# A change to a kernel

A Trainium2 kernel in Tile. Each change is traced through the code before it is run; then its result is given, and at the end why.

## The inputs

From the reference program:

~~~python
D_MODEL = 1024
BATCH = 1
SEQ = 1024
DEPTH = 1
MIX_WIDTH = D_MODEL
ATTN_WIDTH = MIX_WIDTH // 2
POOL_WIDTH = MIX_WIDTH - ATTN_WIDTH
HEAD_DIM = 64
N_HEADS = ATTN_WIDTH // HEAD_DIM
POOL_WINDOWS = (2, 4, 8, 16)
N_POOL_GROUPS = len(POOL_WINDOWS)
POOL_GROUP = POOL_WIDTH // N_POOL_GROUPS
D_FF = 4 * D_MODEL
PLE_DIM = 256
Q_BLOCK = 128
LN_EPS = 1e-5
RMS_EPS = 1e-6
DN_ALPHA = float((2 * DEPTH) ** 0.25)
DN_BETA = float((8 * DEPTH) ** -0.25)
PROJ_WIDTH = 3 * ATTN_WIDTH + POOL_WIDTH
kernel_name = "hymba_stickbreak_pool_deepnorm"
_first_inputs = setup_inputs
_narrow_inputs = setup_inputs
~~~

The reference program's inputs, by name, type and shape:

~~~text
x: float32 [1, 1024, 1024]
p: float32 [1, 1, 1024, 256]
emb_ln_g: float32 [1024]
emb_ln_b: float32 [1024]
w_in: float32 [1, 1024, 2048]
attn_out_g: float32 [1, 512]
w_pool: float32 [1, 4, 128, 128]
pool_scale: float32 [1, 512]
w_out: float32 [1, 1024, 1024]
ln1_g: float32 [1, 1024]
ln1_b: float32 [1, 1024]
w_up: float32 [1, 1024, 4096]
w_down: float32 [1, 4096, 1024]
ln2_g: float32 [1, 1024]
ln2_b: float32 [1, 1024]
w_ple: float32 [1, 256, 1024]
w_ple_gate: float32 [1, 1024, 1024]
ln3_g: float32 [1, 1024]
ln3_b: float32 [1, 1024]
~~~

## The kernel

This version passes the check below.

~~~python
from contextlib import ExitStack
import concourse.bass as bass
import concourse.tile as tile
from concourse import mybir
from concourse.masks import make_identity
from concourse._compat import with_exitstack
F32 = mybir.dt.float32
F32R = mybir.dt.float32r
AF = mybir.ActivationFunctionType
ALU = mybir.AluOpType
AX = mybir.AxisListType
PSUM = bass.MemoryType.PSUM
DRAM = bass.MemoryType.DRAM
P = 128
S = 1024
D = 1024
NT = S // P
NK = D // P
CH = 512
NH = 8
HD = 64
FF = 4096
NF = FF // P
WINDOWS = (2, 4, 8, 16)
PAD = 16
ALPHA = float(2 ** 0.25)
LN_EPS = 1e-5
RMS_EPS = 1e-6
@with_exitstack
def hymba_layer(ctx: ExitStack, tc: tile.TileContext, x, p, emb_g, emb_b, w_in, attn_g, w_pool,
                pool_scale, w_out, ln1_g, ln1_b, w_up, w_down, ln2_g, ln2_b, w_ple, w_gate,
                ln3_g, ln3_b, out):
    nc = tc.nc
    V, A, G, T = nc.vector, nc.scalar, nc.gpsimd, nc.tensor
    x, out, p = x[0], out[0], p[0, 0]
    w_in, w_pool, w_out, w_up, w_down = w_in[0], w_pool[0], w_out[0], w_up[0], w_down[0]
    w_ple, w_gate = w_ple[0], w_gate[0]
    const = ctx.enter_context(tc.tile_pool(name="const", bufs=1))
    small = ctx.enter_context(tc.tile_pool(name="small", bufs=4))
    sb = ctx.enter_context(tc.tile_pool(name="sb", bufs=1))
    pspool = ctx.enter_context(tc.tile_pool(name="ps", bufs=1, space=PSUM))
    dram = ctx.enter_context(tc.tile_pool(name="dram", bufs=1, space=DRAM))
    BUFS = {"X": 16, "K": 13, "V": 4, "ra": 4, "at": 4, "VS": 2, "DG": 1, "wr": 2, "wt": 4}
    def slot(tag, name, dt=F32):
        return sb.tile([P, 1024], dt, name=name, tag=tag, bufs=BUFS[tag])
    def bank(tag, name="bk"):
        return pspool.tile([P, CH], F32, name=name, tag=tag, bufs=2)
    def split(src, h, l, eng=None):
        A.copy(out=h, in_=src)
        (eng or V).tensor_tensor(out=l, in0=src, in1=h.bitcast(F32), op=ALU.subtract)
    def mm3(ps, lh, ll, rh, rl, start, stop):
        T.matmul(ps, lhsT=lh, rhs=rh, start=start, stop=False)
        T.matmul(ps, lhsT=lh, rhs=rl, start=False, stop=False)
        T.matmul(ps, lhsT=ll, rhs=rh, start=False, stop=stop)
    def load(dst, src):
        nc.sync.dma_start(out=dst, in_=src)
    def load_split(src, h, l, shape=None, eng=None):
        raw = slot("wr", "wraw")
        load(raw.rearrange(*shape[:1], **shape[1]) if shape else raw, src)
        split(raw, h, l, eng)
    def load_rows(tag, vec, name):
        t = slot(tag, name)
        load(t, vec.unsqueeze(0).broadcast_to([P, D]))
        return t
    def col_block(w, c0):
        h, l = slot("wt", "wh", F32R), slot("wt", "wl", F32R)
        sh = ("p (k c) -> p k c", dict(c=P))
        load_split(w[:, c0:c0 + P].rearrange("(k p) c -> p k c", p=P), h, l, sh)
        return h.rearrange(sh[0], **sh[1]), l.rearrange(sh[0], **sh[1])
    def layer_norm(src, dst, g, b, tag="", st=None, done=None):
        if st is None:
            st = small.tile([P, 2, 6], F32, name="st", tag="st" + tag)
            for n in range(2):
                V.bn_stats(out=st[:, n, :], in_=src[:, n * CH:(n + 1) * CH])
        mv = small.tile([P, 2], F32, name="mv", tag="mv" + tag)
        V.bn_aggr(out=mv, in_=st)
        var = small.tile([P, 1], F32, name="var", tag="var" + tag)
        V.tensor_scalar_add(out=var, in0=mv[:, 1:2], scalar1=LN_EPS)
        rs = small.tile([P, 1], F32, name="rs", tag="rs" + tag)
        G.tensor_tensor(out=rs, in0=var, in1=mhalf[:, 0:1], op=ALU.pow)
        parts = [slice(0, CH), slice(CH, D)] if done else [slice(0, D)]
        for cs in parts:
            V.scalar_tensor_tensor(out=dst[:, cs], in0=src[:, cs], scalar=mv[:, 0:1],
                                   in1=g[:, cs], op0=ALU.subtract, op1=ALU.mult)
        for cs in parts:
            V.scalar_tensor_tensor(out=dst[:, cs], in0=dst[:, cs], scalar=rs, in1=b[:, cs],
                                   op0=ALU.mult, op1=ALU.add)
            if done:
                done(cs)
    def transposed(src, tags, k0, n):
        tp = bank(tags, "tp")
        for j in range(n):
            T.transpose(tp[:, j * P:(j + 1) * P], src[:, (k0 + j) * P:(k0 + j + 1) * P], ident)
        return tp[:, 0:n * P].rearrange("p (k t) -> p k t", t=P)
    ident = const.tile([P, P], F32, name="ident")
    make_identity(nc, ident)
    mhalf = const.tile([P, 16], F32, name="mhalf")
    V.memset(mhalf, -0.5)
    rc = const.tile([P, 16], F32, name="rc")
    for i in range(16):
        V.memset(rc[:, i:i + 1], 1.0 / (i + 1))
    hm = const.tile([P, 2], F32, name="hm")
    V.memset(hm, 0.0)
    V.memset(hm[0:HD, 0:1], 1.0 / HD)
    V.memset(hm[HD:P, 1:2], 1.0 / HD)
    eps = const.tile([P, 1], F32, name="eps")
    V.memset(eps, RMS_EPS)
    hb = const.tile([2, P], F32, name="hb")
    hp = bank("b6", "hp")
    T.transpose(hp[0:2, 0:P], hm, ident)
    A.activation(out=hb, in_=hp[0:2, 0:P], func=AF.Copy, scale=float(HD))
    osc = const.tile([P, NK], F32, name="osc")
    xspill = dram.tile([NT, P, D], F32, name="xspill")
    xh = [[slot("X", "xh", F32R).rearrange("p (k t) -> p k t", t=CH) for _ in range(4)]
          for _ in range(2)]
    xl = [[slot("X", "xl", F32R).rearrange("p (k t) -> p k t", t=CH) for _ in range(4)]
          for _ in range(2)]
    def x_ap(parts, k, c):
        return parts[c][k // 2][:, k % 2, :]
    g0, b0, wv = None, None, []
    for kk in range(4):
        wv.append((slot("at" if kk < 2 else "ra", "wvh", F32R),
                   slot("at" if kk < 2 else "ra", "wvl", F32R)))
    vraw = [slot("V", f"vraw{j}") for j in range(4)]
    def norm0(i):
        nonlocal g0, b0
        xt = slot("K", "xt")
        load(xt, x[i * P:(i + 1) * P, :])
        if i == 0:
            g0 = load_rows("K", emb_g, "g0")
            b0 = load_rows("K", emb_b, "b0")
            for kk, (h, l) in enumerate(wv):
                load_split(w_in[kk * 256:(kk + 1) * 256, 1024:1536]
                           .rearrange("(k p) c -> p k c", p=P), h, l,
                           ("p (k c) -> p k c", dict(c=CH)), G if kk % 2 else V)
        xn = slot("K", "xn")
        layer_norm(xt, xn, g0, b0)
        load(xspill[i], xn)
        ts = slice(i % 4 * P, (i % 4 + 1) * P)
        for q in range(2):
            tp = transposed(xn, "b4", 4 * q, 4)
            for m in range(2):
                split(tp[:, 2 * m:2 * m + 2, :], xh[i // 4][2 * q + m][:, :, ts],
                      xl[i // 4][2 * q + m][:, :, ts])
    def values(i):
        ts = slice(i % 4 * P, (i % 4 + 1) * P)
        pv = bank("b0", "pv")
        for k in range(NK):
            wh, wl = wv[k // 2]
            cs = slice(k % 2 * CH, (k % 2 + 1) * CH)
            mm3(pv, x_ap(xh, k, i // 4)[:, ts], x_ap(xl, k, i // 4)[:, ts], wh[:, cs], wl[:, cs],
                k == 0, k == NK - 1)
        for j in range(4):
            A.copy(out=vraw[j][:, i * P:(i + 1) * P], in_=pv[:, j * P:(j + 1) * P])
    class Stream:
        def __init__(self):
            self.parts, self.names, self.due, self.rate = [], [], 0.0, 0.0
        def add(self, steps, name=None):
            self.parts.append(steps)
            self.names.append(name)
        def run(self, n):
            while n > 0 and self.parts:
                if next(self.parts[0], None) is None:
                    self.parts.pop(0)
                    self.names.pop(0)
                else:
                    n -= 1
        def share(self, amount):
            self.due += amount * self.rate
            self.run(int(self.due))
            self.due -= int(self.due)
        def until(self, name):
            while name in self.names:
                self.run(1)
        def finish(self):
            self.run(1 << 30)
    fill = Stream()
    rows = [slice(0, HD), slice(HD, P)]
    blocks = []
    for pr in range(4):
        blocks += [pr * P, 512 + pr * P]
    blocks += [1536 + g * P for g in (3, 2, 1, 0)]
    loaded = {}
    def fetch(c0):
        if c0 not in loaded:
            loaded[c0] = col_block(w_in, c0)
    def proj_chunk(c0, c, evacuate):
        fetch(c0)
        wh, wl = loaded[c0]
        pq = bank("b0", "pq")
        for k in range(NK):
            mm3(pq, wh[:, k, :], wl[:, k, :], x_ap(xh, k, c), x_ap(xl, k, c),
                k == 0, k == NK - 1)
            if k == 1 and blocks.index(c0) + 1 < len(blocks):
                fetch(blocks[blocks.index(c0) + 1])
            if k == NK - 1:
                evacuate(slice(c * CH, (c + 1) * CH), pq)
            yield True
    def queries_keys(pr):
        t = {}
        def q_out(cs, pq):
            if "qs" not in t:
                t["qs"] = [slot("K", "qs", F32R) for _ in range(2)]
            for j in range(2):
                r, r2, qs = rows[j], rows[1 - j], t["qs"][j]
                A.copy(out=qs[r, cs], in_=pq[r])
                V.tensor_tensor(out=qs[r2, cs], in0=pq[r], in1=qs.bitcast(F32)[r, cs],
                                op=ALU.subtract)
        def k_out(cs, pq):
            if "kl" not in t:
                t["kl"] = slot("K", "kl", F32R)
                t["kh"] = [slot("K", "kh", F32R) for _ in range(2)]
            for j in range(2):
                r, kh = rows[j], t["kh"][j]
                hf = kh.bitcast(F32)
                A.copy(out=kh[r, cs], in_=pq[r])
                V.tensor_tensor(out=t["kl"][r, cs], in0=pq[r], in1=hf[r, cs], op=ALU.subtract)
                nc.sync.dma_start(out=hf[rows[1 - j], cs], in_=hf[r, cs])
        for c in range(2):
            fill.add(proj_chunk(pr * P, c, q_out))
            fill.add(proj_chunk(512 + pr * P, c, k_out), (pr, c))
        return t
    def head_parts(t, j):
        return t["qs"][j], t["qs"][j][rows[j]], t["kh"][j], t["kl"][rows[j]]
    pspill = dram.tile([NT, P, D], F32, name="pspill")
    def embed_start(half):
        praw = slot("VS", "praw").rearrange("p (i e) -> p i e", e=256)
        load(praw, p[half * CH:(half + 1) * CH, :].rearrange("(i q) e -> q i e", q=P))
        if half == 0:
            for k in range(2):
                pw.append((slot("K", "pwh", F32R), slot("K", "pwl", F32R)))
                load_split(w_ple[k * P:(k + 1) * P, :], *pw[k], eng=G)
        ph, pl = [slot("K", nm, F32R).rearrange("p (k t) -> p k t", t=CH) for nm in ("ph", "pl")]
        for i in range(4):
            ts = slice(i * P, (i + 1) * P)
            split(transposed(praw[:, i, :], "b6", 0, 2), ph[:, :, ts], pl[:, :, ts])
        pt.append((ph, pl))
    def embed(i):
        ts = slice(i % 4 * P, (i % 4 + 1) * P)
        ph, pl = pt[i // 4]
        pe = slot("VS", "pe")
        for c in range(2):
            cs = slice(c * CH, (c + 1) * CH)
            ps = bank("b2", "pe")
            for k in range(2):
                mm3(ps, ph[:, k, ts], pl[:, k, ts], pw[k][0][:, cs], pw[k][1][:, cs],
                    k == 0, k == 1)
            A.copy(out=pe[:, cs], in_=ps)
        load(pspill[i], pe)
    pw, pt = [], []
    heads = {pr: queries_keys(pr) for pr in range(4)}
    norm0(0)
    load(osc[:, 0:4], attn_g[0].rearrange("(k p) -> p k", p=P))
    load(osc[:, 4:8], pool_scale[0].rearrange("(k p) -> p k", p=P))
    for i in range(NT):
        if i + 1 < NT:
            norm0(i + 1)
        if i in (1, 4):
            embed_start(i // 4)
        values(i)
        if i > 0:
            embed(i - 1)
        if i in (4, 6):
            fill.run(8)
    embed(NT - 1)
    fill.until((0, 0))
    diag = slot("DG", "diag")
    V.memset(diag, 0.0)
    V.tensor_copy(out=diag[:, S - P:S], in_=ident)
    oraw = {}
    RATES = (0.37, 0.6)
    def head_values(pr, j):
        vs = slot("VS", "vs", F32R).rearrange("p (t d) -> p t d", d=P)
        vv = vraw[pr].rearrange("p (t d) -> p t d", d=P)[:, :, j * HD:(j + 1) * HD]
        split(vv, vs[:, :, 0:HD], vs[:, :, HD:P])
        return vs
    class Tile:
        def __init__(self, pr, j, t):
            self.pr, self.j, self.t, self.n = pr, j, t, (t + 1) * P
    def weigh(k):
        if k.t == 0:
            k.vs = head_values(k.pr, k.j)
        else:
            k.vs = tiles[tiles.index(k) - 1].vs
        t, n = k.t, k.n
        qs, qh, kh, kl = head_parts(heads[k.pr], k.j)
        if n <= CH:
            ra = slot("ra", "ra")
            rr, aa = ra[:, 0:CH], ra[:, CH:S]
        else:
            rr, aa = slot("ra", "rr"), slot("ra", "aa")
        for c in range(0, n, CH):
            e = min(n, c + CH)
            z = bank("b2", "z")[:, 0:e - c]
            T.matmul(z, lhsT=qs[:, t * P:(t + 1) * P], rhs=kh[:, c:e], start=True, stop=False)
            T.matmul(z, lhsT=qh[:, t * P:(t + 1) * P], rhs=kl[:, c:e], start=False, stop=True)
            A.activation(out=rr[:, c:e], in_=z, func=AF.Sigmoid, scale=-0.125)
            A.activation(out=aa[:, c:e], in_=z, func=AF.Sigmoid, scale=0.125)
        V.tensor_tensor_scan(out=rr[:, 0:n][:, ::-1], data0=rr[:, 0:n][:, ::-1],
                             data1=diag[:, S - n:S][:, ::-1], initial=0.0,
                             op0=ALU.mult, op1=ALU.add)
        V.tensor_tensor(out=aa[:, 0:n - 1], in0=aa[:, 0:n - 1], in1=rr[:, 1:n], op=ALU.mult)
        G.memset(aa[:, n - 1:n], 0.0)
        k.aa = aa
    def turn(k):
        if k.t % 2 == 0:
            k.parts = []
            for c in range(0, k.t + 2, 4):
                k.parts.append([slot("at", nm, F32R).rearrange("p (k t) -> p k t", t=2 * P)
                                for nm in ("ath", "atl")])
        else:
            k.parts = tiles[tiles.index(k) - 1].parts
        us = slice(k.t % 2 * P, (k.t % 2 + 1) * P)
        for c in range(0, k.t + 1, 4):
            m = min(4, k.t + 1 - c)
            tr = transposed(k.aa, "b4", c, m)
            h, l = k.parts[c // 4]
            split(tr, h[:, 0:m, us], l[:, 0:m, us])
    def gather(k):
        o, nb = bank("b6", "o"), k.t + 1
        todo = [(i, 0) for i in range(nb)] + [(i, 1) for i in range(nb)][::-1]
        for n, (i, w) in enumerate(todo):
            s0 = P if i == nb - 1 else 0
            T.matmul(o[:, s0:2 * P], lhsT=k.vs[:, i, :],
                     rhs=k.parts[i // 4][w][:, i % 4, s0:2 * P],
                     start=(n == 0), stop=(n == len(todo) - 1))
        ob = small.tile([HD, 2 * P], F32, name="ob", bufs=2)
        A.copy(out=ob, in_=o[HD:P, 0:2 * P])
        if k.pr not in oraw:
            oraw[k.pr] = slot("K", "oraw")
        V.tensor_tensor(out=oraw[k.pr][rows[k.j], (k.t - 1) * P:(k.t + 1) * P],
                        in0=o[0:HD, 0:2 * P], in1=ob, op=ALU.add)
    def rms_square(pr):
        sq[pr] = slot("ra", "sq")
        A.activation(out=sq[pr], in_=oraw[pr], func=AF.Square)
    def rms_stats(pr):
        ms[pr] = slot("V", "ms")[0:2, :]
        for c in range(2):
            cs = slice(c * CH, (c + 1) * CH)
            pm = bank("b6", "pm")
            T.matmul(pm[0:2, :], lhsT=hm, rhs=sq[pr][:, cs], start=True, stop=True)
            A.activation(out=ms[pr][:, cs], in_=pm[0:2, :], func=AF.Identity, bias=eps[0:2])
        wide = small.tile([P, 16], F32, name="wide", bufs=2)
        for j in range(2):
            nc.sync.dma_start(out=wide[j * HD:(j + 1) * HD], in_=ms[pr][j:j + 1, :])
        G.tensor_tensor(out=wide, in0=wide, in1=mhalf, op=ALU.pow)
        for j in range(2):
            nc.sync.dma_start(out=ms[pr][j:j + 1, :], in_=wide[j * HD:(j + 1) * HD])
    def rms_apply(pr):
        for c in range(2):
            cs = slice(c * CH, (c + 1) * CH)
            pb = bank("b6", "pb")
            T.matmul(pb, lhsT=hb, rhs=ms[pr][:, cs], start=True, stop=True)
            V.scalar_tensor_tensor(out=oraw[pr][:, cs], in0=oraw[pr][:, cs],
                                   scalar=osc[:, pr:pr + 1], in1=pb, op0=ALU.mult, op1=ALU.mult)
    pooled = {}
    def pool_steps(g):
        t = {}
        def u_out(cs, pq):
            if not t:
                t["h"], t["l"] = slot("K", "uh", F32R), slot("K", "ul", F32R)
            split(pq, t["h"][:, cs], t["l"][:, cs])
        return [proj_chunk(1536 + g * P, c, u_out) for c in range(2)] + [pool_group(g, t)]
    def pool_group(g, t):
        uh, ul = t["h"], t["l"]
        w = WINDOWS[g]
        wpr = small.tile([P, P], F32, name="wpr", bufs=1)
        load(wpr, w_pool[g])
        wph = small.tile([P, P], F32R, name="wph", bufs=1)
        wpl = small.tile([P, P], F32R, name="wpl", bufs=1)
        split(wpr, wph, wpl)
        y = slot("K", "y")
        for c in range(2):
            cs = slice(c * CH, (c + 1) * CH)
            pp = bank("b0", "pp")
            mm3(pp, wph, wpl, uh[:, cs], ul[:, cs], True, True)
            A.activation(out=y[:, cs], in_=pp, func=AF.Identity, scale=osc[:, 4 + g:5 + g])
            yield True
        s, n = y, 1
        while n < w:
            s2 = slot("K", "s2")
            G.tensor_tensor(out=s2[:, n:], in0=s[:, n:], in1=s[:, 0:S - n], op=ALU.add)
            A.copy(out=s2[:, 0:n], in_=s[:, 0:n])
            s, n = s2, 2 * n
        d = pooled[g] = slot("V", "pooled")
        V.scalar_tensor_tensor(out=d, in0=s, scalar=1.0 / w, in1=y, op0=ALU.mult,
                               op1=ALU.subtract)
        e = small.tile([P, 16], F32, name="e", bufs=2)
        V.tensor_tensor(out=e[:, 0:w - 1], in0=s[:, 0:w - 1], in1=rc[:, 0:w - 1], op=ALU.mult)
        V.tensor_tensor(out=d[:, 0:w - 1], in0=e[:, 0:w - 1], in1=y[:, 0:w - 1],
                        op=ALU.subtract)
    sq, ms = {}, {}
    tiles = [Tile(pr, j, t) for pr in range(4) for j in range(2) for t in range(NT)]
    groups = [pool_steps(g) for g in (3, 2, 1, 0)]
    for g in range(4):
        fill.add(groups[g][0])
        if g:
            fill.add(groups[g - 1][2])
        fill.add(groups[g][1])
    fill.add(groups[3][2])
    later = {}
    with tc.manual_schedule(engines={mybir.EngineType.PE}):
        for n in range(-2, len(tiles)):
            if n >= 0:
                k = tiles[n]
                turn(k)
            if n + 2 < len(tiles):
                ahead = tiles[min(n + 4, len(tiles) - 1)]
                if ahead.j == 0 and ahead.t % 4 == 0:
                    fill.until((ahead.pr, ahead.t // 4))
                weigh(tiles[n + 2])
            fill.rate = RATES[0] if n < 48 else RATES[1]
            if n < 0:
                fill.run(2)
            else:
                fill.share(k.n / P + 1.5)
                if k.t % 2:
                    gather(k)
                for f, *args in later.pop(n, ()):
                    f(*args)
                if k.j == 1 and k.t == NT - 1:
                    rms_square(k.pr)
                    later.setdefault(n + 2, []).append((rms_stats, k.pr))
                    later.setdefault(n + 8, []).append((rms_apply, k.pr))
        fill.run(4)
        rms_stats(3)
        fill.finish()
        rms_apply(3)
    def up_weights(f):
        h, l = slot("wt", "wh", F32R), slot("wt", "wl", F32R)
        sh = ("p (k c) -> p k c", dict(c=P))
        load_split(w_up[:, f * P:(f + 1) * P].rearrange("(k p) c -> p k c", p=P), h, l, sh, G)
        return h.rearrange(sh[0], **sh[1]), l.rearrange(sh[0], **sh[1])
    mixh, mixl = {}, {}
    NG = NF // 2
    korder = (7, 6, 5, 4, 0, 1, 2, 3)
    def mix(k):
        mixh[k], mixl[k] = slot("X", "mixh", F32R), slot("X", "mixl", F32R)
        split(pooled[k - 4] if k >= 4 else oraw[k], mixh[k], mixl[k])
    g1 = load_rows("VS", ln1_g[0], "g1")
    b1 = load_rows("VS", ln1_b[0], "b1")
    xres = [slot("ra" if i < 4 else "at", f"xres{i}") for i in range(NT)]
    for i in range(NT):
        load(xres[i], xspill[i])
    x1h, x1l = [], []
    tags = iter(["K"] * 13 + ["V"] * 3)
    for c in range(2):
        x1h.append([])
        x1l.append([])
        for q in range(4):
            x1h[c].append(slot(next(tags), "x1h", F32R).rearrange("p (k t) -> p k t", t=CH))
            x1l[c].append(slot(next(tags), "x1l", F32R).rearrange("p (k t) -> p k t", t=CH))
    accs = ("b0", "b2", "b4")
    engines = {"V": V, "G": G}
    takes = ("VVVVVVVV", "VGVGVGVG", "GGGGGGGG")
    for r0 in range(0, NT, 3):
        tiles = range(r0, min(NT, r0 + 3))
        acc = {(i, c): bank(accs[i - r0], "acc") for i in tiles for c in range(2)}
        for n, k in enumerate(korder):
            wh, wl = slot("wt", "wh", F32R), slot("wt", "wl", F32R)
            load_split(w_out[k * P:(k + 1) * P, :], wh, wl, eng=engines[takes[r0 // 3][n]])
            if r0 == 0:
                mix(k)
            for i in tiles:
                ts = slice(i * P, (i + 1) * P)
                for c in range(2):
                    cs = slice(c * CH, (c + 1) * CH)
                    mm3(acc[i, c], mixh[k][:, ts], mixl[k][:, ts], wh[:, cs], wl[:, cs],
                        n == 0, n == NK - 1)
        if r0 + 3 >= NT:
            upw = {(0, f): up_weights(f) for f in range(2)}
        for i in tiles:
            for c in range(2):
                cs = slice(c * CH, (c + 1) * CH)
                V.scalar_tensor_tensor(out=xres[i][:, cs], in0=xres[i][:, cs], scalar=ALPHA,
                                       in1=acc[i, c], op0=ALU.mult, op1=ALU.add)
            layer_norm(xres[i], xres[i], g1, b1)
            ts = slice((i % 4) * P, (i % 4 + 1) * P)
            for q in range(2):
                tp = transposed(xres[i], "b6", 4 * q, 4)
                for m in range(2):
                    split(tp[:, 2 * m:2 * m + 2, :], x1h[i // 4][2 * q + m][:, :, ts],
                          x1l[i // 4][2 * q + m][:, :, ts])
    parts = {}
    for name in ("a11", "a12", "a22", "s1", "s2", "s3", "s4",
                 "b11", "b21", "b22", "t1", "t2", "t3", "t4"):
        t = slot("X", name, F32R)
        parts[name] = t[:, 0:CH], t[:, CH:S]
    value = {}
    for name, tag in (("a1", "X"), ("a2", "X"), ("b1", "V"), ("b2", "DG")):
        t = slot(tag, name)
        value[name] = t
        value[name + "1"], value[name + "2"] = t[:, 0:CH], t[:, CH:S]
    PLAIN = {"a11": "a11", "a12": "s2", "a21": "s1", "a22": "a22",
             "b11": "b11", "b12": "t1", "b22": "t2", "b21": "t4"}
    def part(name, of=None, eng=None):
        split(value[of or name], *parts[name], eng or (V if name[0] in "as" else G))
    def sub(dst, a, b, op=ALU.subtract):
        (V if dst[0] == "a" else G).tensor_tensor(out=value[dst], in0=value[a], in1=value[b],
                                                  op=op)
    def up(g, name):
        c, f = int(name[1]) - 1, int(name[2]) - 1
        if (g, f) not in upw:
            upw[g, f] = up_weights(2 * g + f)
        wh, wl = upw[g, f]
        pu = bank("b0", "pu")
        for k in range(NK):
            mm3(pu, wh[:, k, :], wl[:, k, :], x1h[c][k // 2][:, k % 2, :],
                x1l[c][k // 2][:, k % 2, :], k == 0, k == NK - 1)
        rl = value[name]
        A.activation(out=rl, in_=pu, func=AF.Relu)
        V.tensor_tensor(out=rl, in0=rl, in1=rl, op=ALU.mult)
    def down_weights(g):
        for r in range(2):
            load(value["b%d" % (r + 1)], w_down[(2 * g + r) * P:(2 * g + r + 1) * P, :])
    ORDER = ("a21", "a11", "a22", "a12")
    FIRST = ("a11", "a12", "a21", "a22")
    def operands(n):
        if n == 0:
            part("b11")
            sub("b11", "b12", "b11")
            sub("b12", "b22", "b12")
        if n == 1:
            part("a11")
            sub("a11", "a11", "a21")
            part("t1", "b11")
            sub("b11", "b22", "b11")
            part("t2", "b11")
            sub("b11", "b21", "b11")
        if n == 2:
            part("a22")
            sub("a21", "a21", "a22", ALU.add)
            sub("a22", "a22", "a11")
            part("s2", "a22")
            part("s1", "a21")
            part("s3", "a11")
            part("t4", "b11")
            part("t3", "b12")
        if n == 3:
            part("a12")
            sub("a12", "a12", "a22")
            part("s4", "a12")
            part("b22")
            part("b21")
    def plain_operands(n):
        for name in (("a11", "b11"), ("a12", "b12", "b22"), ("a21", "b21"), ("a22",))[n]:
            part(PLAIN[name], name)
    started = set()
    u2 = [slot("VS", "u2") for _ in range(2)]
    def into(r, t, c, src, eng=None):
        i, cs = 4 * r + t, slice(c * CH, (c + 1) * CH)
        if (i, c) in started:
            (eng or V).tensor_tensor(out=xres[i][:, cs], in0=xres[i][:, cs], in1=src, op=ALU.add)
        else:
            started.add((i, c))
            V.scalar_tensor_tensor(out=xres[i][:, cs], in0=xres[i][:, cs], scalar=ALPHA,
                                   in1=src, op0=ALU.mult, op1=ALU.add)
    def shared(t):
        return u2[t // 2][:, t % 2 * CH:(t % 2 + 1) * CH]
    products = (("a11", "b11", ("u", (0, 0))), ("s2", "t2", ("u",)),
                ("s1", "t1", ((0, 1), (1, 1))), ("a22", "t4", ((1, 0),)),
                ("s3", "t3", ((1, 0), (1, 1))), ("s4", "b22", ((0, 1),)),
                ("a12", "b21", ((0, 0),)))
    turns = [0]
    def down_bank():
        turns[0] += 1
        return bank(("b2", "b4", "b6")[turns[0] % 3], "pd")
    def down(n):
        (a, b, to), t = products[n // 4], n % 4
        (ah, al), (bh, bl), ts = parts[a], parts[b], slice(t * P, (t + 1) * P)
        ps = down_bank()
        mm3(ps, ah[:, ts], al[:, ts], bh, bl, True, True)
        for d in to:
            if d != "u":
                into(d[0], t, d[1], ps)
            elif "u%d" % t not in started:
                started.add("u%d" % t)
                A.copy(out=shared(t), in_=ps)
            else:
                V.tensor_tensor(out=shared(t), in0=shared(t), in1=ps, op=ALU.add)
    def plain(i):
        r, t = i // 4, i % 4
        ts = slice(t * P, (t + 1) * P)
        for c in range(2):
            ps = down_bank()
            for f in range(2):
                (ah, al), (bh, bl) = [parts[PLAIN[name]] for name in
                                      ("a%d%d" % (r + 1, f + 1), "b%d%d" % (f + 1, c + 1))]
                mm3(ps, ah[:, ts], al[:, ts], bh, bl, f == 0, f == 1)
            into(r, t, c, ps)
    down_weights(0)
    for name in FIRST:
        up(0, name)
    for n in range(4):
        operands(n)
    for g in range(NG - 1):
        last = g + 1 == NG - 1
        for n, name in enumerate(FIRST if last else ORDER):
            if n == 0:
                down_weights(g + 1)
            up(g + 1, name)
            for m in range(7 * n, 7 * n + 7):
                down(m)
            if last and n >= 1:
                r, c = ((0, 1), (1, 0), (1, 1))[n - 1]
                for t in range(4):
                    into(r, t, c, shared(t), G)
            (plain_operands if last else operands)(n)
    gw, graw = [], []
    tags = iter(["K"] * 13 + ["V"] * 3)
    raws = iter(["wr"] * 2 + ["wt"] * 4 + ["wr"] * 2)
    g2 = load_rows("VS", ln2_g[0], "g2")
    b2 = load_rows("VS", ln2_b[0], "b2")
    def gate_rest(k):
        h, l = gw[k]
        G.tensor_tensor(out=l, in0=graw[k], in1=h.bitcast(F32), op=ALU.subtract)
    for k in range(NK):
        gw.append((slot(next(tags), "gwh", F32R), slot(next(tags), "gwl", F32R)))
        graw.append(slot(next(raws), "graw"))
        load(graw[k], w_gate[k * P:(k + 1) * P, :])
        A.copy(out=gw[k][0], in_=graw[k])
        if k < 6:
            gate_rest(k)
    g3 = load_rows("DG", ln3_g[0], "g3")
    b3 = load_rows("V", ln3_b[0], "b3")
    x2 = {}
    def norm2(i):
        layer_norm(xres[i], xres[i], g2, b2, "2")
    def turn2(i):
        x2[i] = [slot("X", nm, F32R).rearrange("p (k t) -> p k t", t=P) for nm in ("x2h", "x2l")]
        tps = [transposed(xres[i], "b0", 4 * q, 4) for q in range(2)]
        for q, tp in enumerate(tps):
            A.copy(out=x2[i][0][:, 4 * q:4 * q + 4, :], in_=tp)
        return tps
    def rest2(i, tps):
        for q, tp in enumerate(tps):
            ks = slice(4 * q, 4 * q + 4)
            V.tensor_tensor(out=x2[i][1][:, ks, :], in0=tp, in1=x2[i][0].bitcast(F32)[:, ks, :],
                            op=ALU.subtract)
    def gate(i, sg, pe, cs, c, eng):
        (xh2, xl2) = x2[i]
        pg = bank("b6" if c % 2 else "b4", "pg")[:, 0:cs.stop - cs.start]
        for k in range(NK):
            mm3(pg, xh2[:, k, :], xl2[:, k, :], gw[k][0][:, cs], gw[k][1][:, cs],
                k == 0, k == NK - 1)
        A.activation(out=sg[:, cs], in_=pg, func=AF.Sigmoid)
        eng.tensor_tensor(out=sg[:, cs], in0=sg[:, cs], in1=pe[:, cs], op=ALU.mult)
    def merge(i, sg, cs):
        V.scalar_tensor_tensor(out=xres[i][:, cs], in0=xres[i][:, cs], scalar=ALPHA,
                               in1=sg[:, cs], op0=ALU.mult, op1=ALU.add)
    def store(i, cs):
        load(out[i * P:(i + 1) * P, cs], xres[i][:, cs])
    halves = (slice(0, CH), slice(CH, D))
    quarters = [slice(c, c + 256) for c in range(0, D, 256)]
    with tc.manual_schedule(engines={mybir.EngineType.PE, mybir.EngineType.DVE}):
        with tc.manual_schedule(engines={mybir.EngineType.Pool}):
            plain(0)
            plain(1)
            norm2(0)
            for k in (6, 7):
                gate_rest(k)
            for i in range(2, 5):
                plain(i)
            norm2(1)
        tps = turn2(0)
        rest2(0, tps)
        for i in range(5, NT):
            plain(i)
        for i in range(NT):
            last = i == NT - 1
            sg, pe = slot("X", "sg"), slot("X", "pe")
            load(pe, pspill[i])
            if not last:
                gate(i, sg, pe, halves[0], 0, G)
                tps = turn2(i + 1)
                gate(i, sg, pe, halves[1], 1, G)
            if i:
                layer_norm(xres[i - 1], xres[i - 1], g3, b3)
                store(i - 1, slice(0, D))
            if not last:
                rest2(i + 1, tps)
                if i + 2 < NT:
                    norm2(i + 2)
                for cs in halves:
                    merge(i, sg, cs)
        st = small.tile([P, 4, 6], F32, name="st", tag="st4")
        for c, cs in enumerate(quarters):
            gate(i, sg, pe, cs, c, V)
            merge(i, sg, cs)
            V.bn_stats(out=st[:, c, :], in_=xres[i][:, cs])
        layer_norm(xres[i], xres[i], g3, b3, st=st, done=lambda cs: store(i, cs))
_INS = ['x', 'p', 'emb_ln_g', 'emb_ln_b', 'w_in', 'attn_out_g', 'w_pool', 'pool_scale', 'w_out',
        'ln1_g', 'ln1_b', 'w_up', 'w_down', 'ln2_g', 'ln2_b', 'w_ple', 'w_ple_gate',
        'ln3_g', 'ln3_b']
_OUTS = [((1, 1024, 1024), 'float32')]
def kernel(**inputs):
    import numpy as _np
    import concourse.bacc as _bacc
    import concourse.tile as _tile
    from concourse import mybir as _mybir
    from concourse.bass_utils import run_bass_kernel_spmd as _run
    nc = _bacc.Bacc("TRN2", target_bir_lowering=False, num_devices=1)
    arrays, args = {}, []
    for name in _INS:
        a = _np.ascontiguousarray(inputs[name])
        arrays[f"in_{name}_dram"] = a
        args.append(nc.dram_tensor(f"in_{name}_dram", a.shape, _mybir.dt.from_np(a.dtype), kind="ExternalInput").ap())
    for i, (shape, dtype) in enumerate(_OUTS):
        dt = _mybir.dt.from_np(_np.dtype(dtype))
        args.append(nc.dram_tensor(f"out_{i}_dram", shape, dt, kind="ExternalOutput").ap())
    with _tile.TileContext(nc, schedule_with_timeline_sim=True) as tc:
        hymba_layer(tc, *args)
    r = _run(nc, [arrays], core_ids=[0])
    got = tuple(r.results[0][f"out_{i}_dram"] for i in range(len(_OUTS)))
    return got[0]
~~~

## The check

Each version is built for the chip and then run in the instruction-level simulator with its race detector on. The run must end, and the outputs must be finite and agree with the reference within bounds. A version can fail by a data race, a semaphore race, a deadlock, NaN or inf, wrong values, a read of memory that it has not written, or a refusal by the build. The simulator fills memory that was never written with NaN and refuses most reads of bytes that still belong to an earlier tile. Tile gives a tile its slot at its first write; tiles of one tag take their slots in the order in which the code first writes them, while other ready work may be reordered; a deadlock over slots is found when the kernel is built. The race detector takes semaphore waits and drains, with what follows from them, as order. Queue order serves between TensorE's matmuls and transposes, except in the row-tile case below; on another engine it does not order a compute instruction's write after an earlier compute instruction's read, whatever the distance. It also counts as data races, when nothing orders them, two engines on one PSUM bank and 32-partition quadrant, reads included; two matmuls from different row tiles of one tiling mode into one bank and quadrant; and two Pool instructions in which different Q7 cores both read or both write the same 16 partitions, the cores being counted from each operand's start partition. A wait on an engine's compute instruction covers its earlier compute instructions. Most reads of SBUF or PSUM bytes last written under another tensor's name are refused, padding included.

## Change 1, to the kernel above

~~~diff
--- before.py
+++ after.py
@@ -117,28 +117,24 @@
           for _ in range(2)]
     def x_ap(parts, k, c):
         return parts[c][k // 2][:, k % 2, :]
-    g0, b0, wv = None, None, []
+    wv, xt, xn = [], {}, {}
     for kk in range(4):
         wv.append((slot("at" if kk < 2 else "ra", "wvh", F32R),
                    slot("at" if kk < 2 else "ra", "wvl", F32R)))
     vraw = [slot("V", f"vraw{j}") for j in range(4)]
+    def fetch0(i):
+        xt[i] = slot("K", "xt")
+        load(xt[i], x[i * P:(i + 1) * P, :])
+    def fetch_wv(kk):
+        load_split(w_in[kk * 256:(kk + 1) * 256, 1024:1536]
+                   .rearrange("(k p) c -> p k c", p=P), *wv[kk],
+                   ("p (k c) -> p k c", dict(c=CH)), G if kk % 2 else V)
     def norm0(i):
-        nonlocal g0, b0
-        xt = slot("K", "xt")
-        load(xt, x[i * P:(i + 1) * P, :])
-        if i == 0:
-            g0 = load_rows("K", emb_g, "g0")
-            b0 = load_rows("K", emb_b, "b0")
-            for kk, (h, l) in enumerate(wv):
-                load_split(w_in[kk * 256:(kk + 1) * 256, 1024:1536]
-                           .rearrange("(k p) c -> p k c", p=P), h, l,
-                           ("p (k c) -> p k c", dict(c=CH)), G if kk % 2 else V)
-        xn = slot("K", "xn")
-        layer_norm(xt, xn, g0, b0)
-        load(xspill[i], xn)
+        xn[i] = slot("K", "xn")
+        layer_norm(xt[i], xn[i], g0, b0)
         ts = slice(i % 4 * P, (i % 4 + 1) * P)
         for q in range(2):
-            tp = transposed(xn, "b4", 4 * q, 4)
+            tp = transposed(xn[i], "b4", 4 * q, 4)
             for m in range(2):
                 split(tp[:, 2 * m:2 * m + 2, :], xh[i // 4][2 * q + m][:, :, ts],
                       xl[i // 4][2 * q + m][:, :, ts])
@@ -229,7 +225,7 @@
         if half == 0:
             for k in range(2):
                 pw.append((slot("K", "pwh", F32R), slot("K", "pwl", F32R)))
-                load_split(w_ple[k * P:(k + 1) * P, :], *pw[k], eng=G)
+                load_split(w_ple[k * P:(k + 1) * P, :], *pw[k])
         ph, pl = [slot("K", nm, F32R).rearrange("p (k t) -> p k t", t=CH) for nm in ("ph", "pl")]
         for i in range(4):
             ts = slice(i * P, (i + 1) * P)
@@ -246,23 +242,44 @@
                 mm3(ps, ph[:, k, ts], pl[:, k, ts], pw[k][0][:, cs], pw[k][1][:, cs],
                     k == 0, k == 1)
             A.copy(out=pe[:, cs], in_=ps)
-        load(pspill[i], pe)
+        embedded[i] = pe
+    def leave_embed(i):
+        load(pspill[i], embedded[i])
+    embedded = {}
     pw, pt = [], []
     heads = {pr: queries_keys(pr) for pr in range(4)}
-    norm0(0)
-    load(osc[:, 0:4], attn_g[0].rearrange("(k p) -> p k", p=P))
-    load(osc[:, 4:8], pool_scale[0].rearrange("(k p) -> p k", p=P))
-    for i in range(NT):
-        if i + 1 < NT:
-            norm0(i + 1)
-        if i in (1, 4):
-            embed_start(i // 4)
-        values(i)
-        if i > 0:
-            embed(i - 1)
-        if i in (4, 6):
-            fill.run(8)
-    embed(NT - 1)
+    def leave0(i):
+        load(xspill[i], xn[i])
+    with tc.manual_schedule(engines={mybir.EngineType.SP}):
+        embed_start(0)
+        fetch0(0)
+        g0 = load_rows("K", emb_g, "g0")
+        b0 = load_rows("K", emb_b, "b0")
+        fetch_wv(0)
+        fetch0(1)
+        fetch_wv(1)
+        norm0(0)
+        embed(0)
+        fetch0(2)
+        fetch_wv(2)
+        fetch_wv(3)
+        load(osc[:, 0:4], attn_g[0].rearrange("(k p) -> p k", p=P))
+        load(osc[:, 4:8], pool_scale[0].rearrange("(k p) -> p k", p=P))
+        for i in range(NT):
+            if i + 3 < NT:
+                fetch0(i + 3)
+            if i + 1 < NT:
+                norm0(i + 1)
+            if i == 3:
+                embed_start(1)
+            if i + 1 < NT:
+                embed(i + 1)
+            values(i)
+            if i:
+                leave_embed(i - 1)
+                leave0(i - 1)
+    leave_embed(NT - 1)
+    leave0(NT - 1)
     fill.until((0, 0))
     diag = slot("DG", "diag")
     V.memset(diag, 0.0)
~~~

### Trace

1. The diff, hunk by hunk.
   - Prologue hunk: `xt` and `xn` become dictionaries. `fetch0(i)` loads x into an `xt` (tag K), and `fetch_wv(kk)` loads and splits one `wv` pair (tags wr, at/ra). `norm0` keeps only the norm, transposes and splits; its `xspill` store is removed.
   - `embed_start`: the `pw` split moves from G to V (tag K).
   - `embed`: the `pspill` store moves to `leave_embed(i)`, with `pe` (tag VS) kept in `embedded`.
   - Main loop: wrapped in `tc.manual_schedule(engines={mybir.EngineType.SP})`. `embed_start(0)` comes first and `embed_start(1)` at `i == 3`. `embed(i + 1)` precedes `values(i)`. Spill stores for i-1 end the trip. The two `fill.run(8)` calls are gone. The last stores sit outside the block.

2. Names and legality. `g0` and `b0` are locals of the enclosing function, assigned before `norm0(0)` runs, so the closure finds them. `pt[0]` and `pw` exist before `embed(0)`. `pt[1]` is appended at i=3 before `embed(4)` in the same trip. `embedded = {}` is bound before any call of `embed`. The V subtraction of `pw` has two SBUF inputs starting at partition 0 and an SBUF output, which is legal.

3. Does every reader have a writer? `xt[0]`, `xt[1]` and `xt[2]` are fetched before the loop. Trip i fetches `xt[i+3]`, so trips 0 to 4 give 3 to 7. `norm0(i+1)` always finds its tile. `wv[0..3]` are all filled before `values(0)`. `xspill` is stored by `leave0(0..6)` in trips 1 to 7, and `leave0(7)` follows. `pspill` has the same coverage. No unwritten read arises here.

4. PSUM. `embed` uses b2, the `praw` transposes b6, `norm0` b4 and `values` b0, with two banks each. Every user evacuates its bank through A or V in the same helper, without help from SP. No PSUM tag has a holder that depends on a later SP instruction. Closed.

5. Tag K, 13 slots. First writes in order: pwh, pwl, pwh, pwl, ph, pl (6), xt0 (7), g0 (8), b0 (9), xt1 (10), xn0 (11), xt2 (12), xt3 (13). xn1 is the 14th, and xt0 is free once V has read it in `norm0(0)`. In trip 1, xt4 takes xt1's slot after `norm0(1)`.

6. Question: can xn2 in trip 1 get a slot? Held are the eight constants and `ph`/`pl` tiles, xt2, xt3, xt4, xn0 and xn1, which is 13. xn0 is released by `load(xspill[i], xn[i])` of `leave0(0)`, at the end of trip 1. The SP instructions in between are `leave_embed(0)` and `leave0(0)`; both need only data that V and A have already produced. xn2 is written by V, and SP is not blocked on it. In trip 2, xt5 takes xt2's slot after `norm0(2)`, and `leave0(0)` is already past. Trip 2 repeats with xn3 and `leave0(1)`. Tag K closes through trip 2, since each spill needed is ahead of the next K load in SP order.

7. Tag VS, `"VS": 2`. The users in this phase are `praw` (written by an SP load) and `pe` (written by `A.copy`). First writes in code order:
   - `embed_start(0)`: praw, slot 0.
   - `embed(0)`: pe0, slot 1.
   - Trip 0, `embed(1)`: pe1, slot 0, after the T transposes have read praw.
   - Trip 1, `embed(2)`: pe2 needs slot 1, held by pe0. `leave_embed(0)` at the end of trip 1 releases it, and nothing on SP waits for pe2 before that. Fine.
   - Trip 2, `embed(3)`: pe3 needs slot 0, held by pe1. `leave_embed(1)` at the end of trip 2 releases it. Fine.
   - Trip 3, `embed_start(1)`: praw is the next VS tile.

8. Question: which slot can the second praw take? At that point pe2 holds slot 1 and pe3 holds slot 0. The only reader of pe2 is `load(pspill[i], embedded[i])` with i=2. It runs under `if i: leave_embed(i - 1)` at the end of trip 3. The only reader of pe3 is `leave_embed(3)`, in trip 4.

9. The SP order of trip 3, as the code writes it, is:
   - `fetch0(6)`;
   - `load(praw, p[512:1024])` from `embed_start(1)`;
   - `leave_embed(2)`;
   - `leave0(2)`.

   `load` is always `nc.sync.dma_start`, so all of these belong to SP. The block puts SP under `manual_schedule`, so they keep code order. The praw load needs the store of pe2 to have finished, and that store stands behind the praw load on the same engine.

10. Can anything break the cycle? A manual order on SP alone leaves A, V and T free to reorder, but none of them reads pe2 or pe3. Slots for VS follow write order, so praw cannot pass pe2 or pe3, and pe4 comes later still. Could praw run before pe3 takes its slot? pe3 is written earlier in the code under the same tag, so it takes its slot first; and the freed slot is pe1's, which pe3 claims. No third VS buffer exists, and `BUFS` is unchanged.

11. Comparison with the earlier code on this spot. There each `pspill` store was inside `embed`, ahead of any later praw load, and SP had no manual order. At `i == 4` the older code had issued the stores of pe0 to pe2 before praw. The delay of one store past `embed(i+1)` and the fixed SP order together make the new cycle.

12. Remaining places. The weight loads through `wr` rotate on splits by A with V or G, none waiting on SP. The splits of `wv` write at/ra tiles, which are first used here. Removing `fill.run(8)` only postpones projection chunks to `fill.until((0, 0))`, which drains the parts up to that name. The `leave_embed(7)` and `leave0(7)` stores outside the block are ordinary tracked DMAs. None of these adds an unordered access, since Tile derives the waits from tile accesses.

13. Weighing. The forecast rests on one certain fault: in trip 3 the load into the second `praw` waits for a VS slot that only `leave_embed(2)`, later in SP's fixed order, can release. It does not depend on timing, and the build should find it while assigning slots, before any simulation could show a race or wrong value. No other fault was found ahead of it.

Verdict before the run: it deadlocks (chance of passing: 4 in 100).

### Result

The version deadlocked.

~~~text
DeadlockException: Deadlock detected!
Tile b2_4668 (needed by I-4672, InstDMACopy from kernel.py::56) is waiting for a slot of tag 'DG' of pool 'sb' (bufs=1); all of that tag's slots are held by diag_946.
Tile wpr_3643 (needed by I-3644, InstDMACopy from kernel.py::56) is waiting for a slot of tag 'wpr' (without tag= or offset=, a tile's tag is its name) of pool 'small' (bufs=1); all of that tag's slots are held by wpr_3401.
Tile wph_3403 (needed by I-3405, InstTensorCopy from kernel.py::49) is waiting for a slot of tag 'wph' (without tag= or offset=, a tile's tag is its name) of pool 'small' (bufs=1); all of that tag's slots are held by wph_3157.
Tile wh_909 (needed by I-913, InstTensorCopy from kernel.py::49) is waiting for a slot of tag 'wt' of pool 'sb' (bufs=4); all of that tag's slots are held by wh_859, wh_872, wl_860, wl_873.
Tile wraw_1226 (needed by I-1227, InstDMACopy from kernel.py::56) is waiting for a slot of tag 'wr' of pool 'sb' (bufs=2); all of that tag's slots are held by wraw_1066, wraw_911.
Tile praw_517 (needed by I-518, InstDMACopy from kernel.py::56) is waiting for a slot of tag 'VS' of pool 'sb' (bufs=2); all of that tag's slots are held by pe_357, pe_437.
If the tiles on a line above must be live at the same time, raise bufs= for their tag or give some of them another tag.
  line 728, in kernel: with _tile.TileContext(nc, schedule_with_timeline_sim=True) as tc:
~~~

## Trying a fix

Steps 8 to 10 found this fault. The message's `praw_517` is the second `praw`, and its tag VS has `bufs=2`, held by `pe_357` and `pe_437`, likely pe2 and pe3. The repair must put the store of pe2 ahead of the `praw` load in SP's fixed order.

~~~diff
--- before.py
+++ after.py
@@ -271,4 +271,6 @@
             if i + 1 < NT:
                 norm0(i + 1)
+            if i:
+                leave_embed(i - 1)
             if i == 3:
                 embed_start(1)
@@ -277,5 +279,4 @@
             values(i)
             if i:
-                leave_embed(i - 1)
                 leave0(i - 1)
     leave_embed(NT - 1)
~~~

In trip 3 the store of pe2 now precedes the `praw` load and frees a VS slot. pe4 follows once the transposes have read `praw`; pe5 waits for pe3's store in trip 4. Tag K stays within 13: embed(3) frees the old `ph` and `pl`, and `norm0(4)` frees xt4 for the new `pl`. The other lines of the message look downstream. A slot cycle in the later phases, hidden until now, is the remaining risk. Chance of passing: 87 in 100.

The patched version passed the check.

The run confirms that the slot cycle is gone and that no second fault stops the check; the patched version was not run on a chip. The patch cures the fault. SP's order changes in trip 3 alone: the second `praw` load gives up its place ahead of `leave_embed(2)`. "The repair must put the store of pe2 ahead" is too strong, since a third VS slot, or another tag with a free slot, would also break the cycle if SBUF has room for it.

## Why change 1 failed

The check's text says that a tile needs a slot at its first write; a build in which every release that could free one for the waiter stands behind it in one engine's fixed order deadlocks. Before the change each `pspill` store stood inside `embed`, and SP had no manual order, so the stores that free VS were ahead of the second `praw` load.

On a chip. The build stops while the instructions are being ordered, so no program exists and nothing reaches a chip.

The trace in hindsight. The forecast was right, by the right cause. Steps 7 to 10 decided it.

Step 4 is false in "without help from SP" and "No PSUM tag has a holder that depends on a later SP instruction". The b2 bank of `embed(2)` is emptied by `A.copy(out=pe[:, cs], in_=ps)`, whose `pe` needs the slot that `leave_embed(0)` frees in trip 1, later in the SP order. That wait resolves in the patched version too, so it is not the fault.

Step 12 is false in "none waiting on SP". The message shows a split (I-913) waiting for a `wt` slot. The matmuls of the first projection block, which free such slots, also read `xh[1]`, and the norms that fill it need `x` tiles that SP loads in later trips.

The K count of 13 in step 6 recounts correctly, and the patched version passed with that tag unchanged.

To carry over. When a queue is under a manual order, check for each instruction on it that waits for a slot, directly or through other engines, that what releases the slot does not stand behind it on that queue. Count the tag's slots across every kind of tile that shares it.
